# A change to a kernel

A Trainium2 kernel in raw Bass. Each change is traced through the code before it is run; then its result is given, and at the end why.

## The inputs

From the reference program:

~~~python
D_MODEL = 1024
BATCH = 1
SEQ = 512
DEPTH = 2
DEC_BATCH = 8
DEC_SEQ = 8
PAST_LEN = 2048
PAGE_SIZE = 128
HEAD_DIM = 64
N_MIXERS = 4
H_A = D_MODEL // (N_MIXERS * HEAD_DIM)
H_B = D_MODEL // (N_MIXERS * HEAD_DIM)
H_C = D_MODEL // (N_MIXERS * HEAD_DIM)
H_D = D_MODEL // (N_MIXERS * HEAD_DIM)
MIX_WIDTH = (H_A + H_B + H_C + H_D) * HEAD_DIM
DK_B = HEAD_DIM // 2
GLA_RANK = 16
GLA_TAU = 16.0
CHUNK = 64
Q_BLOCK = 128
ROPE_THETA = 500000.0
ROPE_DIMS = HEAD_DIM // 4
DILATIONS = ((128, 1), (512, 4), (2048, 16))
MAX_WINDOW = 2048
SB_BIAS_INIT = -6.0
D_FF = 2 * D_MODEL
EPS = 1e-6
PROJ_SIZES = (
    H_A * HEAD_DIM, H_A * HEAD_DIM, H_A * HEAD_DIM, H_A, H_A, H_A * HEAD_DIM,
    H_B * DK_B, H_B * DK_B, H_B * HEAD_DIM, H_B * HEAD_DIM, GLA_RANK,
    H_C * HEAD_DIM, H_C * HEAD_DIM, H_C * HEAD_DIM,
    H_D * HEAD_DIM, H_D * HEAD_DIM, H_D * HEAD_DIM,
)
N_IN = sum(PROJ_SIZES)
kernel_name = "hybrid_mlstm_gla_dilated_stickbreak_decoder_step"
~~~

The reference program's inputs, by name, type and shape:

~~~text
x_prompt: float32 [1, 512, 1024]
x_sample: float32 [8, 8, 1024]
cache_sb_k: float32 [2, 160, 128, 4, 64]
cache_sb_v: float32 [2, 160, 128, 4, 64]
page_table: int32 [8, 16]
cache_win_k: float32 [2, 8, 2048, 4, 64]
cache_win_v: float32 [2, 8, 2048, 4, 64]
state_mlstm_c: float32 [2, 8, 4, 64, 64]
state_mlstm_n: float32 [2, 8, 4, 64]
state_mlstm_m: float32 [2, 8, 4]
state_gla_s: float32 [2, 8, 4, 32, 64]
g_ffn1_pre: float32 [2, 1024]
w_ffn1_in: float32 [2, 1024, 4096]
w_ffn1_out: float32 [2, 2048, 1024]
g_ffn1_post: float32 [2, 1024]
g_mix_pre: float32 [2, 1024]
w_in: float32 [2, 1024, 3352]
b_ig: float32 [2, 4]
b_fg: float32 [2, 4]
g_head_a: float32 [2, 256]
w_gla_a2: float32 [2, 16, 128]
b_gla_a: float32 [2, 128]
g_head_b: float32 [2, 256]
b_sb: float32 [2, 4]
w_out: float32 [2, 1024, 1024]
g_mix_post: float32 [2, 1024]
g_ffn2_pre: float32 [2, 1024]
w_ffn2_in: float32 [2, 1024, 4096]
w_ffn2_out: float32 [2, 2048, 1024]
g_ffn2_post: float32 [2, 1024]
~~~

## The kernel

This version passes the check below. Parts that the changes do not touch are left out, as marked.

~~~python
from contextlib import ExitStack, contextmanager
import numpy as np
import concourse.bass as bass
from concourse import mybir
ALU = mybir.AluOpType
ACT = mybir.ActivationFunctionType
AX = mybir.AxisListType
F32 = mybir.dt.float32
I32 = mybir.dt.int32
F32R = mybir.dt.float32r
D_MODEL = 1024
SEQ = 512
DEPTH = 2
DEC_BATCH = 8
DEC_SEQ = 8
PAST_LEN = 2048
PAGE = 128
N_PAGES = PAST_LEN // PAGE
N_POOL = DEC_BATCH * N_PAGES * 5 // 4
# ... lines 20 to 31 left out
P = 128
# ... lines 33 to 37 left out
TILES = PT_TILES + 1
# ... lines 39 to 45 left out
NEAR = DILATIONS[1][0]
FAR_TILES = (PAST_LEN - NEAR) // (2 * P)
WIN_TILES = FAR_TILES + NEAR // P
UT = 4
SG = 4
GROUPS = DEC_BATCH // SG
# ... lines 52 to 54 left out
def constants():
    f = np.float32
    c = {}
    c["ident"] = np.eye(P, dtype=f)
    p = np.arange(P)
    u = np.arange(SEQ)
    def log_count(delta):
# ... lines 62 to 67 stand in the diff
    s = np.arange(NS)
    same = s[:, None] // DEC_SEQ == s[None, :] // DEC_SEQ
    ok = same & (s[None, :] >= s[:, None])
    c["s_turned_mask"] = np.where(ok, 0, NEG).astype(f)
    c["s_gla_mask"] = ok.astype(f)
    rs, rh, rq = p // (H * DEC_SEQ), p // DEC_SEQ % H, p % DEC_SEQ
    row = np.zeros((P, WIN_TILES * P), f)
    for t in range(WIN_TILES):
        if t < FAR_TILES:
            pos = t * 2 * P + p // 8 * 16 + p % 8
        else:
            pos = PAST_LEN - NEAR + (t - FAR_TILES) * P + p
        row[:, t * P:(t + 1) * P] = log_count(PAST_LEN + rq[:, None] - pos[None, :])
    c["s_win_mask"] = row
    g = np.arange(GROUPS)
    mine = (g[:, None, None] * SG + rs[None, :, None]) == (s // DEC_SEQ)[None, None, :]
# ... lines 84 to 96 left out
    c["keep_b"] = np.repeat(np.where(start, 0, 1)[None], P, 0).astype(f)
    q = np.arange(DEC_BATCH // 2)
    req = 2 * q[None, :] + (p // HD)[:, None]
    c["pair_tokens"] = (req[:, :, None] == (s // DEC_SEQ)[None, None, :]).astype(f)
    c["pair_last"] = ((req.T[None] * DEC_SEQ + DEC_SEQ - 1) == s[:, None, None]).astype(f)
    c["token_request"] = ((s // DEC_SEQ)[:, None] == np.arange(DEC_BATCH)[None, :]).astype(f)
    c["request_tokens"] = np.repeat(c["token_request"].T[None], P, 0).copy()
    c["gla_head"] = ((p // DK_B)[:, None] == np.arange(H)[None, :]).astype(f)
    c["gla_cols"] = np.repeat(c["gla_head"], HD, axis=1)
    inv = np.float32(THETA) ** (-np.arange(ROPE_HALF, dtype=f) / np.float32(ROPE_HALF))
    pos = np.concatenate([np.arange(SEQ), PAST_LEN + np.arange(NS) % DEC_SEQ, np.zeros(P - NS)]).astype(f)
    ang = (pos[:, None] * inv[None, :].astype(f)).astype(f)
    for name, fn in (("cos", np.cos), ("sin", np.sin)):
        c[name] = fn(ang).astype(f).reshape(TILES, P, ROPE_HALF).transpose(1, 0, 2).copy()
# ... lines 111 to 119 stand in the diff
        with st2:
            block = st2.enter_context(nc.Block())
            yield S, sb, block
        nums = sorted(s.num for s in S.values())
        while nums:
            run = 1
            while run < len(nums) and nums[run] == nums[0] + run:
                run += 1
            nc.all_engine_barrier(sems_to_clear=range(nums[0], nums[0] + run))
            nums = nums[run:]
# ... lines 130 to 145 left out
WEIGHT_SEMS = "raw_loaded0 raw_loaded1 w_hi w_lo chunk_done "
def weight_buffers(sb, raw=None):
    return dict(raw=raw if raw is not None else sb("w_raw", [P, 2, SLOT]),
                hi=sb("w_hi", [P, 2, SLOT], F32R), lo=sb("w_lo", [P, 2, SLOT], F32R))
# ... lines 150 to 162 left out
PRE_SEMS = "pre_gain_loaded rms_done inv_done normed turned h_hi h_lo "
def pre_buffers(sb, work):
    return dict(gain=sb("gain", [P, D_MODEL]), rms=sb("pre_rms", [P, TILES]), inv=sb("pre_inv", [P, TILES]),
                normed=work.rearrange("p (s n) -> p s n", s=2),
                hi=sb("h_hi", [P, KC, NT], F32R), lo=sb("h_lo", [P, KC, NT], F32R))
# ... lines 168 to 181 left out
def pre_vector(dve, E, S, W, B):
# ... lines 183 to 186 left out
    for t in range(TILES + 1):
        if t < TILES:
# ... lines 189 to 191 left out
            dve.scalar_tensor_tensor(B["normed"][:r, t % 2, :], E["x"][:r, t, :], B["inv"][:r, t:t + 1],
                                     B["gain"][:r, :], ALU.mult, ALU.mult).then_inc(S["normed"], 1)
# ... lines 194 to 213 left out
POST_SEMS = "post_gain_loaded half_done y_squares y_gained y_base y_rms y_inv added x_squares "
# ... lines 215 to 253 left out
    return dict(squares=sb("y_squares", [P, 2, TILES]), base=sb("y_base", [P, TILES]), rms=sb("y_rms", [P, TILES]),
                inv=sb("y_inv", [P, TILES]))
# ... lines 256 to 282 left out
def post_vector(dve, E, S, W, Y, y, gain, nk, base):
    for h in range(2):
# ... lines 285 to 288 left out
        for t, r in enumerate(ROWS):
            dve.wait_ge(S["y_squares"], TILES * h + t + 1)
            dve.tensor_tensor(y[:r, h, t * 512:(t + 1) * 512], E["ps"][:r, t, 0:512], gain[:r, h * 512:(h + 1) * 512],
                              ALU.mult).then_inc(S["y_gained"], 1)
            if h == 1:
# ... lines 294 to 298 left out
                dve.scalar_tensor_tensor(xt, y[:r, :, t * 512:(t + 1) * 512], Y["inv"][:r, t:t + 1], xt,
                                         ALU.mult, ALU.add).then_inc(S["added"], 1)
# ... lines 301 to 308 left out
def ffn(nc, E, l, name, g_pre, w_in, w_out, g_post):
    sems = PRE_SEMS + POST_SEMS + WEIGHT_SEMS + "unit_done silu_done a_done a_hi a_lo"
    WORK = 3 * D_MODEL
    with stage(nc, name, sems) as (S, sb, block):
# ... lines 313 to 325 left out
        def _(sp):
            sp.dma_start(B["gain"][:], layer_row(g_pre, l)).then_inc(S["pre_gain_loaded"], 16)
            def load(slot, n):
                dst = W["raw"][:, slot].rearrange("p (b c f) -> p b c f", b=2, c=KC)
                for b in range(2):
                    sp.dma_start(dst[:, b], w_v[:, b, :, bass.ds(n * P, P)]).then_inc(raw_sem(S, slot), 16)
            load(0, 0)
            load(1, 1)
            with sp.Fori(1, FF // 2) as i:
                for slot in range(2):
                    weight_room(sp, S, 2 * i + slot)
                    load(slot, 2 * i + slot)
            sp.wait_ge(S["normed"], TILES)
            sp.dma_start(B["gain"][:], layer_row(g_post, l)).then_inc(S["post_gain_loaded"], 16)
            post_sync(sp, S, W, w_out, l, FF, FF)
# ... lines 341 to 368 left out
        def _(act):
            pre_scalar(act, E, S, B, lambda n: split_scalar(act, S, W, n, n, 0, False))
            def two_chunks(i, first):
                for slot in range(2):
                    for half in range(2):
                        k = 2 * slot + half
                        if half == 0:
                            act.wait_ge(S["unit_done"], 2 * i + slot + 1)
                        else:
                            act.wait_ge(S["chunk_done"], 2 * i + slot + 1)
                        if not first:
                            act.wait_ge(S["a_lo"], 4 * i + k - 3)
                        act.activation(gate[:, k, :], E["ps"][:, 2 * k, 0:HALF], ACT.Silu).then_inc(S["silu_done"], 1)
                        act.wait_ge(S["a_done"], 4 * i + k + 1)
                        act.activation(a_part(a_hi, i, k), gate[:, k, :], ACT.Copy).then_inc(S["a_hi"], 1)
                    split_scalar(act, S, W, slot, 2 * i + slot + 2, i + 1, True)
            two_chunks(0, True)
            with act.Fori(1, FF // 2) as i:
                two_chunks(i, False)
            post_scalar(act, E, S, W, Y, y_scratch, x_scratch, FF, FF)
        @block.vector
        def _(dve):
            pre_vector(dve, E, S, W, B)
            with dve.Fori(0, FF // 2) as i:
                for slot in range(2):
                    for half in range(2):
                        k = 2 * slot + half
                        dve.wait_ge(S["silu_done"], 4 * i + k + 1)
                        dve.tensor_tensor(gate[:, k, :], gate[:, k, :], E["ps"][:, 2 * k + 1, 0:HALF],
                                          ALU.mult).then_inc(S["a_done"], 1)
                        dve.wait_ge(S["a_hi"], 4 * i + k + 1)
                        dve.tensor_tensor(a_part(a_lo, i, k), gate[:, k, :], a_part(a_hi, i, k).bitcast(F32),
                                          ALU.subtract).then_inc(S["a_lo"], 1)
                    split_vector(dve, S, W, slot, 2 * i + slot + 2)
            post_vector(dve, E, S, W, Y, y, B["gain"], FF, FF)
BLOCKS = (
# ... lines 405 to 417 left out
def project(nc, E, M, l, g_pre, w_in, O):
    sems = PRE_SEMS + WEIGHT_SEMS + "unit_done act_out dve_out ones_set"
    KH = KC // 2
    GATE_COL = W4
    with stage(nc, "pr", sems) as (S, sb, block):
# ... lines 423 to 425 left out
        units = []
# ... lines 427 to 436 left out
        chunks = 2 * len(BLOCKS)
        @block.sync
        def _(sp):
            sp.dma_start(B["gain"][:], layer_row(g_pre, l)).then_inc(S["pre_gain_loaded"], 16)
            for b, (kind, parts) in enumerate(BLOCKS):
                for hc in range(2):
# ... lines 443 to 447 left out
                    if b == 1:
                        (at, src, width), = parts
                        sp.dma_start(dst[:, :, at:at + width], w_v[:, cs, src:src + width]).then_inc(raw_sem(S, hc), 16)
                        for row, part, width in ((GATE_I, "ai", H), (GATE_F, "af", H), (LOWRANK, "blr", RANK)):
                            at = GATE_COL + row
                            sp.dma_start(dst[:, :, at:at + width], w_v[:, cs, COL[part]:COL[part] + width]).then_inc(
                                raw_sem(S, hc), 16)
                    else:
# ... lines 456 to 458 left out
                        for at, src, width in parts:
                            sp.dma_start(dst[:, :, at:at + width], w_v[:, cs, src:src + width]).then_inc(
# ... lines 461 to 516 left out
        def _(act):
            def split(n):
                act.wait_ge(raw_sem(S, n), raw_count(n))
                act.activation(W["hi"][:, n], W["raw"][:, n], ACT.Copy).then_inc(S["w_hi"], 1)
            pre_scalar(act, E, S, B, split)
            for n in range(2, chunks + 2):
                if n < chunks:
                    act.wait_ge(raw_sem(S, n % 2), raw_count(n))
                    act.wait_ge(S["chunk_done"], n - 1)
                    act.activation(W["hi"][:, n % 2], W["raw"][:, n % 2], ACT.Copy).then_inc(S["w_hi"], 1)
                if n % 2 == 1:
                    for u in numbers[(n - 2) // 2]:
                        if u % 2 == 0:
                            unit_wait(act, u)
                            for out, src, scale in copies(u):
                                ins = act.activation(out, src, ACT.Copy, scale=scale)
                            ins.then_inc(S["act_out"], 1)
        @block.vector
        def _(dve):
            dve.memset(M["VA"][:, :, :, HD:HD + 1], 1.0).then_inc(S["ones_set"], 1)
            pre_vector(dve, E, S, W, B)
            for n in range(2, chunks + 2):
                if n < chunks:
                    split_vector(dve, S, W, n % 2, n)
                if n % 2 == 1:
                    for u in numbers[(n - 2) // 2]:
                        if u % 2 == 1:
                            unit_wait(dve, u)
                            for out, src, scale in copies(u):
                                if scale == 1.0:
                                    ins = dve.tensor_copy(out, src)
                                else:
                                    ins = dve.tensor_scalar(out, src, scale, None, ALU.mult)
                            ins.then_inc(S["dve_out"], 1)
HEAD_SEMS = "squared ssq_done root_done root_inv_done head_scaled head_gated head_turned head_out "
def head_vector(dve, S, B, h, gate):
    n = len(PARTS)
    for rs, ts in PARTS:
        dve.tensor_tensor(B["sq"][rs, ts], h[rs, ts], h[rs, ts], ALU.mult).then_inc(S["squared"], 1)
    dve.wait_ge(S["squared"], n)
    for rs, ts in PARTS:
        dve.tensor_reduce(B["ssq"][rs, ts, :], B["sq"][rs, ts].rearrange("p t (h d) -> p t h d", h=H), AX.X,
                          ALU.add).then_inc(S["ssq_done"], 1)
# ... lines 560 to 563 left out
    for rs, ts in PARTS:
        hv = h[rs, ts].rearrange("p t (h d) -> p t h d", h=H)
        dve.tensor_tensor(hv, hv, B["ssq"][rs, ts, :].unsqueeze(3).to_broadcast(list(hv.shape)),
                          ALU.mult).then_inc(S["head_scaled"], 1)
    dve.wait_ge(S["head_scaled"], n)
    for rs, ts in PARTS:
        dve.tensor_tensor(h[rs, ts], h[rs, ts], gate[rs, ts], ALU.mult).then_inc(S["head_gated"], 1)
# ... lines 571 to 578 left out
        for pair in range(2):
# ... lines 580 to 586 left out
        for pair in range(2):
# ... lines 588 to 591 left out
    return dict(sq=sb("sq", [P, TILES, W4]), ssq=sb("ssq", [P, TILES, H]))
def mlstm(nc, E, M, l, I, O, C):
    sems = HEAD_SEMS + ("consts state bias gains dve_step act_step pe_step dve_to_act act_to_dve dve_to_pe "
# ... lines 595 to 598 left out
    with stage(nc, "ml", sems) as (S, sb, block):
# ... lines 600 to 688 left out
        units = [(h, c) for h in range(H) for c in range(TILES)]
# ... lines 690 to 891 left out
def gla(nc, E, M, l, I, O, C):
    NCH = SEQ // CHUNK
    sems = HEAD_SEMS + ("consts params states cleared dve_step low_ready pre_done pre_out y_ready act_to_dve "
# ... lines 895 to 897 left out
    with stage(nc, "gl", sems) as (S, sb, block):
# ... lines 899 to 931 left out
        def chunks(x):
# ... lines 933 to 935 left out
        def _(sp):
            for dst, n in ((keep, "keep_b"), (mask, "gla_mask"), (s_mask, "s_gla_mask"), (head, "gla_head"),
                           (head_cols, "gla_cols"), (req_tok, "request_tokens"), (tok_req, "token_request")):
                sp.dma_start(dst[:], C[n]).then_inc(S["consts"], 16)
            sp.dma_start(w2[:], I["w_gla_a2"][bass.ds(l, 1)].rearrange("o r n -> (o r) n")).then_inc(S["params"], 16)
            sp.dma_start(bias[:], layer_col(I["b_gla_a"], l)).then_inc(S["params"], 16)
            sp.dma_start(gain[:], layer_row(I["g_head_b"], l)).then_inc(S["params"], 16)
            sp.wait_ge(S["cleared"], 2)
            for h in range(H):
                sp.dma_start(s_state[h * DK_B:(h + 1) * DK_B, :, h * HD:(h + 1) * HD],
                             I["state_gla_s"][bass.ds(l, 1), :, h].rearrange("o r d e -> d (o r) e")).then_inc(S["states"], 16)
            n = 0
            sp.wait_ge(S["state_new"], NCH)
            for h in range(H):
                sp.dma_start(O["p_gla_s"][bass.ds(l, 1), 0, h].rearrange("o d e -> (o d) e"),
                             state[h * DK_B:(h + 1) * DK_B, NCH, h * HD:(h + 1) * HD]).then_inc(S["stored"], 16)
            sp.wait_ge(S["s_state_new"], DEC_BATCH)
            for h in range(H):
                sp.dma_start(O["s_gla_s"][bass.ds(l, 1), :, h].rearrange("o r d e -> d (o r) e"),
                             s_state[h * DK_B:(h + 1) * DK_B, :, h * HD:(h + 1) * HD]).then_inc(S["stored"], 16)
            sp.wait_ge(S["stored"], 16 * 2 * H)
        @block.vector
        def _(dve):
            step = stepper(dve, S["dve_step"])
            dve.memset(state[:, 0, :], 0.0).then_inc(S["cleared"], 1)
            dve.memset(s_state[:], 0.0).then_inc(S["cleared"], 1)
# ... lines 962 to 965 left out
            for half in range(2):
                dve.tensor_scalar(y[:, half * HALF:(half + 1) * HALF], ps[:, half, 0:HALF], bias[:, 0:1], None,
                                  ALU.add).then_inc(S["y_ready"], 1)
# ... lines 969 to 980 left out
            for n, (dst, x, e) in enumerate(((qi, BQ, y), (qq, BQ, e1), (kk, BK, mid), (kd, BK, rest))):
                dve.wait_ge(S["exps_done"], n + 1)
                dve.tensor_tensor(dst[:], M["TR"][:, x, :], e[:], ALU.mult).then_inc(S["factors_ready"], 1)
# ... lines 984 to 986 left out
            def spread_query(t):
# ... lines 988 to 990 left out
                dve.tensor_tensor(qh[:, t % 2, :, 0:r], qq[:, tok(t)].unsqueeze(1).to_broadcast([P, H, r]),
                                  head[:].unsqueeze(2).to_broadcast([P, H, r]), ALU.mult).then_inc(S["query_ready"], 1)
            spread_query(0)
            for t, r in enumerate(ROWS):
# ... lines 995 to 1000 left out
                dve.tensor_tensor(att[:r, t % 2, :, 0:r], ps[:r, t % 2, 0:H * r].rearrange("p (h t) -> p h t", h=H),
                                  mk.unsqueeze(1).to_broadcast([r, H, r]), ALU.mult).then_inc(S["att_ready"], 1)
                dve.wait_ge(S["keys_turned"], t + 1)
                dve.tensor_copy(kdt[:r, t, :], ps[:r, 2 + t % 2, 0:P]).then_inc(S["keys_ready"], 1)
                if t < PT_TILES:
                    for j in range(2):
# ... lines 1007 to 1009 left out
                        dve.scalar_tensor_tensor(state[:, c + 1, :], state[:, c, :], whole[:, c:c + 1], upd[:],
                                                 ALU.mult, ALU.add).then_inc(S["state_new"], 1)
                        dve.wait_ge(S["state_new"], c + 1)
            dve.tensor_tensor(s_qi[:], qi[:, SEQ:NT].unsqueeze(1).to_broadcast([P, DEC_BATCH, NS]), req_tok[:],
                              ALU.mult).then_inc(S["s_query_ready"], 1)
            dve.wait_ge(S["keys_ready"], TILES)
            dve.tensor_tensor(s_kd[:], kdt[:NS, PT_TILES, :].unsqueeze(1).to_broadcast([NS, DEC_BATCH, P]),
                              tok_req[:].unsqueeze(2).to_broadcast([NS, DEC_BATCH, P]), ALU.mult).then_inc(S["s_keys_ready"], 1)
            dve.wait_ge(S["out_done"], TILES)
            for s in range(DEC_BATCH):
                dve.wait_ge(S["s_update_done"], s + 1)
                step(dve.tensor_tensor(upd[:], ps[:, 4 + s % 2, 0:W4], head_cols[:], ALU.mult))
                dve.scalar_tensor_tensor(s_state[:, s, :], s_state[:, s, :], whole[:, NCH + s:NCH + s + 1], upd[:],
                                         ALU.mult, ALU.add).then_inc(S["s_state_new"], 1)
# ... lines 1024 to 1055 left out
        def _(pe):
# ... lines 1057 to 1073 left out
            for t, r in enumerate(ROWS):
# ... lines 1075 to 1090 left out
                if t < PT_TILES:
                    for j in range(2):
# ... lines 1093 to 1095 left out
                        else:
                            pe.wait_ge(S["cleared"], 1)
# ... lines 1098 to 1114 left out
def rotary(nc, E, M, l, O, C):
    with stage(nc, "ro", "consts dve_step turned_q turned_k act_out dve_out rotated") as (S, sb, block):
# ... lines 1117 to 1120 left out
        def _(sp):
            sp.dma_start(cos[:], C["cos"]).then_inc(S["consts"], 16)
            sp.dma_start(sin[:], C["sin"]).then_inc(S["consts"], 16)
        @block.vector
        def _(dve):
# ... lines 1126 to 1143 left out
            for n in range(2 * TILES):
                t, pair = n // 2, n % 2
                dve.wait_ge(S["turned_k"], n + 1)
                dve.tensor_copy(M["CKT"][:, pair, tok(t)], E["ps"][:, 2 + n % 2, 0:ROWS[t]]).then_inc(S["dve_out"], 1)
        @block.scalar
        def _(act):
            for n in range(2 * TILES):
                t, pair = n // 2, n % 2
                act.wait_ge(S["turned_q"], n + 1)
                act.activation(M["CQT"][:, pair, tok(t)], E["ps"][:, n % 2, 0:ROWS[t]], ACT.Copy,
                               scale=QK_SCALE).then_inc(S["act_out"], 1)
        @block.tensor
        def _(pe):
            pe.wait_ge(S["rotated"], 4)
            for n in range(2 * TILES):
                t, pair = n // 2, n % 2
                r = ROWS[t]
                if n >= 2:
                    pe.wait_ge(S["act_out"], n - 1)
                    pe.wait_ge(S["dve_out"], 3 * TILES + n - 1)
                pe.transpose(E["ps"][:, n % 2, 0:r], M["CQK"][:r, t, pair * P:(pair + 1) * P],
                             E["ident"][:r, :r]).then_inc(S["turned_q"], 1)
                pe.transpose(E["ps"][:, 2 + n % 2, 0:r], M["CQK"][:r, t, W4 + pair * P:W4 + (pair + 1) * P],
                             E["ident"][:r, :r]).then_inc(S["turned_k"], 1)
def prompt_attention(nc, E, M, l, kind, qT, kT, v, chunk, I, O, C):
    sems = ("consts scores_done z_ready maxima negated sums_done inverse act_step dve_step scanned a_ready "
            "turned pt_act pt_dve out_done out_copied stored")
    window = kind == "window"
    with stage(nc, "pw" if window else "pd", sems) as (S, sb, block):
# ... lines 1173 to 1183 left out
        def _(sp):
            sp.dma_start(mask[:], C["win_mask" if window else "strict_mask"]).then_inc(S["consts"], 16)
            if not window:
                sp.dma_start(bias[:], layer_row(I["b_sb"], l)).then_inc(S["consts"], 16)
            if window:
                n = 0
                for src, pn, sn in ((M["DKV"][:, :, 0:W4], "p_sb_k", "s_sb_k"), (M["DKV"][:, :, W4:], "p_sb_v", "s_sb_v"),
                                    (M["CV"][:], "p_win_v", "s_win_v"), (M["CQK"][:, :, W4:], "p_win_k", "s_win_k")):
                    po = O[pn][bass.ds(l, 1)].rearrange("o b (t p) h d -> p (o b t) (h d)", p=P)
                    so = O[sn][bass.ds(l, 1)].rearrange("o b t h d -> (o b t) (h d)")
                    sp.dma_start(po, src[:, 0:PT_TILES, :]).then_inc(S["stored"], 16)
                    sp.dma_start(so, src[:NS, PT_TILES, :]).then_inc(S["stored"], 16)
                    n += 2
                sp.wait_ge(S["stored"], 16 * n)
# ... lines 1198 to 1230 left out
        def _(dve):
# ... lines 1232 to 1234 left out
            for i in range(PT_TILES):
# ... lines 1236 to 1239 left out
                if window:
                    dve.tensor_tensor(z[:, :, 0:w], ps[:, 0:H, 0:w],
                                      mask[:, SEQ - w:SEQ].unsqueeze(1).to_broadcast([P, H, w]), ALU.add).then_inc(S["z_ready"], 1)
                    dve.wait_ge(S["z_ready"], i + 1)
                    step(dve.tensor_reduce(mx[:], z[:, :, 0:w], AX.X, ALU.max))
                    dve.tensor_scalar(mx[:], mx[:], -1.0, None, ALU.mult).then_inc(S["negated"], 1)
                    dve.wait_ge(S["sums_done"], H * (i + 1))
                    step(dve.reciprocal(total[:], total[:]))
                    dve.tensor_tensor(z[:, :, 0:w], z[:, :, 0:w], total[:].unsqueeze(2).to_broadcast([P, H, w]),
                                      ALU.mult).then_inc(S["a_ready"], 1)
                else:
                    dve.tensor_tensor(z[:, :, 0:w], ps[:, 0:H, 0:w], bias[:, 0:H].unsqueeze(2).to_broadcast([P, H, w]),
                                      ALU.add).then_inc(S["z_ready"], 1)
                    dve.wait_ge(S["z_ready"], i + 1)
                    dve.tensor_tensor(z[:, :, w - P:w], z[:, :, w - P:w], mask[:].unsqueeze(1).to_broadcast([P, H, P]),
                                      ALU.add).then_inc(S["maxima"], 1)
# ... lines 1256 to 1269 left out
        def _(act):
            act.preload_act_table_set("natural_log_exp_and_others")
            for i in range(PT_TILES):
# ... lines 1273 to 1293 left out
                for pair in range(2):
                    act.wait_ge(S["out_done"], H * i + 2 * pair + 2)
                    act.activation(M["mixT"][:, chunk + pair, i * P:(i + 1) * P], ps[:, 6 + pair, 0:P],
                                   ACT.Copy).then_inc(S["out_copied"], 1)
SLOTS = 4
# ... lines 1299 to 1303 left out
def side_plan():
    passes, units, chunks = [], [], []
    nth = {"stick": 0, "window": 0}
    for p, (kind, g) in enumerate(SIDE_ORDER):
        window = kind == "window"
# ... lines 1309 to 1324 left out
        passes.append(dict(kind=kind, window=window, g=g, unit0=unit0, end=end, chunk0=first, chunks=len(groups),
                           row=nth["window"] if window else None))
# ... lines 1327 to 1373 left out
    return dict(passes=passes, units=units, chunks=chunks, turn_at=turn_at, value_at=value_at, ends=ends, ticks=ticks,
                events=events, scored=scored, valued=valued)
def sample_attention(nc, E, M, l, I, C):
    ps = E["ps"]
    DQT, DKT = M["TR"][:, DQ:DQ + 2, :], M["TR"][:, DK:DK + 2, :]
    G = side_plan()
    passes, units, chunks = G["passes"], G["units"], G["chunks"]
    U, NP_ = len(units), len(G["passes"])
    ev_a, ev_b = G["events"]["a"], G["events"]["b"]
    ROW = WIN_TILES * P + NS
    def chunk_scored(c):
        return G["scored"]["new", c["m"]] if c["new"] else G["scored"]["unit", c["unit0"] + len(c["tiles"]) - 1]
    def chunk_valued(c):
        return G["valued"]["new", c["m"]] if c["new"] else G["valued"]["unit", c["unit0"] + len(c["tiles"]) - 1]
    def weighed_at(t, lag):
        return [c for c in chunks if not c["window"] and c["tick"] + lag == t]
    def rows_at(t, lag):
        return [q for q in passes if q["window"] and chunks[q["chunk0"] + q["chunks"] - 1]["tick"] + lag == t]
# ... lines 1392 to 1399 stand in the diff
        zs = sb("zs", [P, Z_SLOTS, UT * P])
        f = sb("f", [P, Z_SLOTS, UT * P])
        zw = sb("zw", [P, GROUPS, ROW])
        one = sb("one", [P, 1])
        win_mask = sb("win_mask", [P, WIN_TILES * P])
        pT = sb("pT", [P, 2, UT * P])
        new_mask = sb("new_mask", [P, 2, GROUPS, NS])
        head_cols = sb("head_cols", [P, W4])
        gather = sb("gather", [P, SG * DEC_SEQ])
# ... lines 1409 to 1423 left out
        def load_unit(sp, values, n):
            m, i, t = units[n]
            c = chunks[m]
            buf, sem = (vn, vsem[n % SLOTS]) if values else (kn, ksem[n % SLOTS])
            slot = buf[:, n % SLOTS]
            if c["window"]:
                cache = I["cache_win_v"] if values else I["cache_win_k"]
                rows_ = cache[bass.ds(l, 1), SG * c["g"]:SG * c["g"] + SG].rearrange("o j r n d -> (o j) r (n d)")
                if t < FAR_TILES:
                    src = rows_[:, t * 2 * P:(t + 1) * 2 * P, :].rearrange("j (a b) x -> j a b x", b=16)
                    for j in range(SG):
                        sp.dma_start(slot[:, j], src[j, :, 0:8]).then_inc(sem, 16)
                else:
                    r0 = PAST_LEN - NEAR + (t - FAR_TILES) * P
                    sp.dma_start(slot, rows_[:, r0:r0 + P, :].rearrange("j p x -> p j x")).then_inc(sem, 16)
            else:
                cache = I["cache_sb_v"] if values else I["cache_sb_k"]
                at = (c["g"] * N_PAGES + t) * SG
                _, pages = nc.values_load_multi_w_load_instructions(
                    E["pages"][0:1, at:at + SG], engines=(sp.engine,), min_val=0, max_val=DEPTH * N_POOL - 1,
                    skip_runtime_bounds_check_because="the page table numbers pages of the pool")
# ... lines 1445 to 1453 stand in the diff
                             (gather[:], "gather_rows"), (pair_head[:], "pair_head"), (bias_rows[:], "bias_rows"),
                             (win_mask[:], "s_win_mask")):
                sp.dma_start(dst, C[src]).then_inc(S["consts"], 16)
# ... lines 1457 to 1467 stand in the diff
                    if n is not None and n + SLOTS < U:
# ... lines 1469 to 1481 stand in the diff
                        pe.wait_ge(S["free_" + name], e - len(banks) + 1)
                    for j in range(SG):
                        mm = pe.transpose(ps[:, banks[e % len(banks)], j * P:(j + 1) * P],
                                          kn[:, n % SLOTS, j, pair * P:(pair + 1) * P], E["ident"][:])
                    mm.then_inc(S["turned_" + name], 1)
            def score_room(m):
                if m >= len(SCORE_BANKS):
                    pe.wait_ge(S["z_ready"], m - len(SCORE_BANKS) + 1)
            def score_unit(n):
                m, i, t = units[n]
                p = chunks[m]["p"]
                pe.wait_ge(S["free_a"], ev_a["k", n] + 1)
                pe.wait_ge(S["free_b"], ev_b["k", n] + 1)
                if i == 0:
                    score_room(m)
                for pair in range(2):
# ... lines 1498 to 1504 stand in the diff
                m = c["m"]
                kT = M["CKT"] if c["window"] else DKT
                score_room(m)
                for pair in range(2):
                    for j in range(SG):
                        mm = pe.matmul(ps[32 * j:32 * j + 32, SCORE_BANKS[m % len(SCORE_BANKS)], 0:NS],
                                       qb[:, c["p"], pair, j].rearrange("p h q -> p (h q)"), kT[:, pair, SEQ:NT],
                                       start=(pair == 0), stop=(pair == 1), tile_position=(0, 32 * j),
                                       skip_group_check=True)
                mm.then_inc(S["scores_done"], 1)
            def turn_weights(c):
                name, events, banks = ("a", ev_a, TURN_A) if c["m"] % 2 == 0 else ("b", ev_b, TURN_B)
                e = events["p", c["m"]]
                if c["window"]:
                    pe.wait_ge(S["row_ready"], passes[c["p"]]["row"] + 1)
# ... lines 1520 to 1529 left out
            def value_unit(m, n):
                c = chunks[m]
                name, events = ("a", ev_a) if m % 2 == 0 else ("b", ev_b)
                pe.wait_ge(S["free_" + name], events["p", m] + 1)
                first = c["first"] and (n is None or n == c["unit0"])
                if first and c["p"] > 0:
                    pe.wait_ge(S["rows_ready"], c["p"])
                if n is None:
                    v_new = M["CV"][:NS, PT_TILES, :] if c["window"] else M["DKV"][:NS, PT_TILES, W4:]
                    mm = pe.matmul(ps[:, OUT_BANK, 0:W4], pT[:NS, m % 2, 0:P], v_new, start=first, stop=c["last"],
# ... lines 1540 to 1546 stand in the diff
                                       start=first, stop=c["last"] and i == len(c["tiles"]) - 1, skip_group_check=True,
                                       tile_position=(0, 32 * j))
                mm.then_inc(S["out_units"], 1)
            def gather_rows(p):
                pe.wait_ge(S["rows_ready"], p + 1)
                if p >= 1:
                    pe.wait_ge(S["out_copied"], p)
                for pair in range(2):
                    mm = pe.matmul(ps[:, GATHER_BANK, pair * 32:pair * 32 + 32], rows[:, pair * P:(pair + 1) * P],
# ... lines 1556 to 1577 left out
        def _(act):
            act.preload_act_table_set("natural_log_exp_and_others")
            def copy_keys(n):
# ... lines 1581 to 1584 left out
                act.activation(kt[:, n % 2, 0], ps[:, TURN_A[e % len(TURN_A)], :], ACT.Copy).then_inc(S["free_a"], 1)
            def copy_weights(c):
# ... lines 1587 to 1589 left out
                if m >= 2:
                    act.wait_ge(S["out_units"], chunk_valued(chunks[m - 2]))
                act.activation(pT[:r, m % 2, 0:w], ps[:r, TURN_A[e % len(TURN_A)], 0:w], ACT.Copy).then_inc(S["free_a"], 1)
            for t in range(G["ticks"]):
                if t < U:
                    copy_keys(t)
                for q in rows_at(t, 1):
                    act.wait_ge(S["negated"], q["row"] + 1)
# ... lines 1598 to 1615 left out
                if t - 1 in G["ends"]:
                    p = G["ends"][t - 1]
                    q = passes[p]
                    chunk, at = (4 if q["window"] else 6), SEQ + SG * DEC_SEQ * q["g"]
# ... lines 1620 to 1624 left out
        def _(dve):
# ... lines 1626 to 1629 left out
            for p, q in enumerate(passes):
                qT = M["CQT"] if q["window"] else DQT
                for pair in range(2):
                    qv = qT[:, pair, SEQ + 32 * q["g"]:SEQ + 32 * q["g"] + 32].rearrange("p (s q) -> p s q", q=DEC_SEQ)
                    dve.tensor_tensor(qb[:, p, pair], qv.unsqueeze(2).to_broadcast([P, SG, H, DEC_SEQ]),
                                      pair_head[:, pair, :].unsqueeze(1).unsqueeze(3).to_broadcast([P, SG, H, DEC_SEQ]),
                                      ALU.mult).then_inc(S["q_ready"], 1)
            dve.wait_ge(S["bias_ready"], 1)
            dve.wait_ge(S["ones_ready"], 1)
            def copy_keys(n):
                e = ev_b["k", n]
                dve.wait_ge(S["turned_b"], e + 1)
                if n >= 2:
                    dve.wait_ge(S["scores_done"], G["scored"]["unit", n - 2])
                dve.tensor_copy(kt[:, n % 2, 1], ps[:, TURN_B[e % len(TURN_B)], :]).then_inc(S["free_b"], 1)
            def copy_weights(c):
                m, e = c["m"], ev_b["p", c["m"]]
                r, w = (P, c["width"]) if not c["new"] else (NS, P)
                dve.wait_ge(S["turned_b"], e + 1)
                if m >= 2:
                    dve.wait_ge(S["out_units"], chunk_valued(chunks[m - 2]))
                dve.tensor_copy(pT[:r, m % 2, 0:w], ps[:r, TURN_B[e % len(TURN_B)], 0:w]).then_inc(S["free_b"], 1)
            def take(c):
# ... lines 1653 to 1659 left out
                else:
                    if c["stick"] >= Z_SLOTS:
                        before = next(x for x in chunks if x["stick"] == c["stick"] - Z_SLOTS)["m"]
                        dve.wait_ge(S["turned_a" if before % 2 == 0 else "turned_b"],
# ... lines 1664 to 1669 left out
            for t in range(G["ticks"]):
                if t < U:
                    copy_keys(t)
                for c in weighed_at(t, 1):
                    s, w = c["stick"], c["width"]
                    dve.wait_ge(S["ln_done"], s + 1)
                    dve.scalar_tensor_tensor(f_of(c), z_of(c), 0.0, f_of(c), ALU.max, ALU.add).then_inc(S["f_done"], 1)
                    dve.wait_ge(S["f_done"], s + 1)
                    carried = 0.0 if c["first"] else f[:, (s - 1) % Z_SLOTS, 0:1]
                    dve.tensor_tensor_scan(f_of(c)[:, ::-1], one[:, 0:1].to_broadcast([P, w]), f_of(c)[:, ::-1], carried,
                                           ALU.mult, ALU.add).then_inc(S["sum_done"], 1)
# ... lines 1681 to 1685 left out
                for q in rows_at(t, 0):
                    dve.wait_ge(S["z_ready"], q["chunk0"] + q["chunks"])
                    dve.tensor_reduce(mx[:, q["g"]:q["g"] + 1], zw[:, q["g"]], AX.X, ALU.max).then_inc(S["maxed"], 1)
                    dve.wait_ge(S["maxed"], q["row"] + 1)
                    dve.tensor_scalar(mx[:, q["g"]:q["g"] + 1], mx[:, q["g"]:q["g"] + 1], -1.0, None,
                                      ALU.mult).then_inc(S["negated"], 1)
# ... lines 1692 to 1694 left out
                if t in G["ends"]:
                    p = G["ends"][t]
                    q = passes[p]
                    if q["window"]:
                        dve.wait_ge(S["row_ready"], q["row"] + 1)
                        dve.reciprocal(total[:, q["g"]:q["g"] + 1], total[:, q["g"]:q["g"] + 1]).then_inc(S["inv_done"], 1)
                        dve.wait_ge(S["inv_done"], q["row"] + 1)
                    dve.wait_ge(S["out_units"], chunk_valued(chunks[q["chunk0"] + q["chunks"] - 1]))
                    if p >= 1:
                        dve.wait_ge(S["gathered"], p)
                    if q["window"]:
                        dve.scalar_tensor_tensor(rows[:], ps[:, OUT_BANK, 0:W4], total[:, q["g"]:q["g"] + 1], head_cols[:],
                                                 ALU.mult, ALU.mult).then_inc(S["rows_ready"], 1)
# ... lines 1708 to 1714 stand in the diff
        hi = sb("mix_hi", [P, KC, NT], F32R)
        lo = sb("mix_lo", [P, KC, NT], F32R)
        gain = sb("gain", [P, D_MODEL])
        Y = post_buffers(sb)
        Y["scale"], Y["eps"] = 1.0 / D_MODEL, EPS
        turned = M["TR"][:].rearrange("p m n -> p (m n)")
        y = turned[:, 0:2 * TILES * 512].rearrange("p (h n) -> p h n", h=2)
# ... lines 1722 to 1724 left out
        def _(sp):
            sp.dma_start(gain[:], layer_row(I["g_mix_post"], l)).then_inc(S["post_gain_loaded"], 16)
            post_sync(sp, S, W, I["w_out"], l, KC, 0)
        @block.tensor
        def _(pe):
            pe.wait_ge(S["mix_lo"], KC)
            post_tensor(pe, E, S, W, hi, lo, KC, 0)
        @block.scalar
        def _(act):
            split_scalar(act, S, W, 0, 0, 0, False)
            split_scalar(act, S, W, 1, 1, 0, False)
            for c in range(KC):
                act.activation(hi[:, c], M["mixT"][:, c], ACT.Copy).then_inc(S["mix_hi"], 1)
            post_scalar(act, E, S, W, Y, y_scratch, x_scratch, KC, 0)
        @block.vector
        def _(dve):
            split_vector(dve, S, W, 0, 0)
            split_vector(dve, S, W, 1, 1)
            for c in range(KC):
                dve.wait_ge(S["mix_hi"], c + 1)
                dve.tensor_tensor(lo[:, c], M["mixT"][:, c], hi[:, c].bitcast(F32), ALU.subtract).then_inc(S["mix_lo"], 1)
            post_vector(dve, E, S, W, Y, y, gain, KC, 0)
def mixing(nc, E, l, I, O, C):
    with ExitStack() as ctx:
        def sb(n, shape, dt=F32):
            return ctx.enter_context(nc.sbuf_tensor(n, shape, dt))
# ... lines 1751 to 1758 left out
        mlstm(nc, E, M, l, I, O, C)
        gla(nc, E, M, l, I, O, C)
        rotary(nc, E, M, l, O, C)
        DQT, DKT = M["TR"][:, DQ:DQ + 2, :], M["TR"][:, DK:DK + 2, :]
        prompt_attention(nc, E, M, l, "window", M["CQT"], M["CKT"], M["CV"], 4, I, O, C)
        prompt_attention(nc, E, M, l, "stick", DQT, DKT, M["DKV"][:, :, W4:], 6, I, O, C)
        sample_attention(nc, E, M, l, I, C)
        output(nc, E, M, l, I)
def program(nc, I, O, C):
    with ExitStack() as ctx:
        def sb(n, shape, dt=F32):
            return ctx.enter_context(nc.sbuf_tensor(n, shape, dt))
        E = dict(
# ... lines 1772 to 1780 stand in the diff
                sp.dma_start(E["x"][:NS, PT_TILES, :], I["x_sample"].rearrange("b t n -> (b t) n")).then_inc(S["loaded"], 16)
                sp.dma_start(E["ident"][:], C["ident"]).then_inc(S["loaded"], 16)
                for g in range(GROUPS):
# ... lines 1784 to 1794 stand in the diff
                act.wait_ge(S["cleared"], 1)
                for t, r in enumerate(ROWS):
                    if t > 0:
                        act.wait_ge(S["squares_done"], t)
                    act.activation(scratch[:r], E["x"][:r, t, :], ACT.Square,
                                   accum_out=E["sumsq"][:r, t:t + 1]).then_inc(S["squares_done"], 1)
        with nc.Fori(0, DEPTH) as l:
            ffn(nc, E, l, "f1", I["g_ffn1_pre"], I["w_ffn1_in"], I["w_ffn1_out"], I["g_ffn1_post"])
            mixing(nc, E, l, I, O, C)
            ffn(nc, E, l, "f2", I["g_ffn2_pre"], I["w_ffn2_in"], I["w_ffn2_out"], I["g_ffn2_post"])
        with stage(nc, "end", "stored") as (S, _sb, block):
            @block.sync
            def _(sp):
                sp.dma_start(O["y_prompt"].rearrange("b (t p) n -> p (b t) n", p=P), E["x"][:, 0:PT_TILES, :]).then_inc(S["stored"], 16)
                sp.dma_start(O["y_sample"].rearrange("b t n -> (b t) n"), E["x"][:NS, PT_TILES, :]).then_inc(S["stored"], 16)
                sp.wait_ge(S["stored"], 32)
# ... lines 1811 to 1826 left out
def kernel(**inputs):
# ... lines 1828 to 1830 left out
    arrays, I, O, C = {}, {}, {}, {}
    for name in INPUTS:
        a = np.ascontiguousarray(inputs[name])
        arrays[f"in_{name}"] = a
        I[name] = nc.dram_tensor(f"in_{name}", a.shape, mybir.dt.from_np(a.dtype), kind="ExternalInput").ap()
    for name, a in constants().items():
        arrays[f"const_{name}"] = a
        C[name] = nc.dram_tensor(f"const_{name}", a.shape, F32, kind="ExternalInput").ap()
    for name, shape in OUTPUTS.items():
        O[name] = nc.dram_tensor(f"out_{name}", shape, F32, kind="ExternalOutput").ap()
# ... lines 1841 to 1843 left out
~~~

## The check

Each version is built for the chip and then run in the instruction-level simulator with its race detector on. The run must end, and the outputs must be finite and agree with the reference within bounds. A version can fail by a data race, a semaphore race, a deadlock, NaN or inf, wrong values, a read of memory that it has not written, or a refusal by the build. The simulator fills memory that was never written with NaN and refuses most reads of bytes that still belong to an earlier tile. The race detector takes semaphore waits and drains, with what follows from them, as order. Queue order serves between TensorE's matmuls and transposes, except in the row-tile case below; on another engine it does not order a compute instruction's write after an earlier compute instruction's read, whatever the distance. It also counts as data races, when nothing orders them, two engines on one PSUM bank and 32-partition quadrant, reads included; two matmuls from different row tiles of one tiling mode into one bank and quadrant; and two Pool instructions in which different Q7 cores both read or both write the same 16 partitions, the cores being counted from each operand's start partition. A wait on an engine's compute instruction covers its earlier compute instructions. Most reads of SBUF or PSUM bytes last written under another tensor's name are refused, padding included.

## Change 1, to the kernel above

~~~diff
--- before.py
+++ after.py
@@ -62,6 +62,7 @@
         n = sum(((delta >= 0) & (delta <= w) & (delta % d == 0)).astype(np.int64) for w, d in DILATIONS)
         return np.where(n > 0, np.log(np.maximum(n, 1)), NEG).astype(f)
     c["win_mask"] = log_count(p[:, None] + (SEQ - P) - u[None, :])
+    c["lane"] = (p % (P // SG))[:, None].astype(f)
     c["strict_mask"] = np.where(p[:, None] > p[None, :], 0, NEG).astype(f)
     c["turned_mask"] = np.where(p[None, :] >= p[:, None], 0, NEG).astype(f)
     c["gla_mask"] = ((p[None, :] >= p[:, None]) & (p[None, :] // CHUNK == p[:, None] // CHUNK)).astype(f)
@@ -111,9 +112,9 @@
     return c
 RESIDENT = ("ident",)
 @contextmanager
-def stage(nc, name, sems):
+def stage(nc, name, sems, kept=None):
     with ExitStack() as st:
-        S = dict(**{s: st.enter_context(nc.semaphore(f"{name}_{s}")) for s in sems.split()})
+        S = dict(**{s: st.enter_context(nc.semaphore(f"{name}_{s}")) for s in sems.split()}, **(kept or {}))
         st2 = ExitStack()
         def sb(n, shape, dt=F32):
             return st.enter_context(nc.sbuf_tensor(f"{name}_{n}", shape, dt))
@@ -1392,8 +1393,9 @@
     sems = ("consts bias_loaded k0 k1 k2 k3 v0 v1 v2 v3 q_ready bias_turned bias_ready turned_a turned_b free_a free_b "
             "scores_done z_ready maxed negated abs_done exp_done ln_done f_done sum_done scanned a_ready row_ready inv_done "
             "out_units rows_ready gathered out_copied ones_ready pages_moved")
-    with stage(nc, "sa", sems) as (S, sb, block):
+    with stage(nc, "sa", sems, E["page_sems"]) as (S, sb, block):
         ksem, vsem = (S["k0"], S["k1"], S["k2"], S["k3"]), (S["v0"], S["v1"], S["v2"], S["v3"])
+        pagesem = (S["page0"], S["page1"], S["page2"], S["page3"])
         kn = sb("kn", [P, SLOTS, SG, W4])
         vn = sb("vn", [P, SLOTS, SG, W4])
         kt = sb("kt", [P, 2, 2, SG * P])
@@ -1445,9 +1447,27 @@
                 for j, page in enumerate(pages):
                     src = cache.rearrange("l q n h d -> (l q) n (h d)")[bass.ds(page, 1)].rearrange("o n x -> (o n) x")
                     sp.dma_start(slot[:, j], src).then_inc(sem, 16)
-        def landed(n):
-            near = [chunks[units[x][0]]["window"] and units[x][2] >= FAR_TILES for x in range(n % SLOTS, n + 1, SLOTS)]
-            return 16 * sum(1 if x else SG for x in near)
+        def gather_pages(pool, n):
+            m, i, t = units[n]
+            cache = I["cache_sb_k"].rearrange("l q (r i) h d -> (l q r) (i h d)", i=SG)
+            at = chunks[m]["g"] * N_PAGES + t
+            pool.indirect_dma_start(kn[:, n % SLOTS].rearrange("p i x -> p (i x)"), None, cache,
+                                    bass.IndirectOffsetOnAxis(ap=E["page_rows"][:, at:at + 1], axis=0)
+                                    ).then_inc(pagesem[n % SLOTS], 16)
+        def keys_of(n, pair, j):
+            if chunks[units[n][0]]["window"]:
+                return kt[:, n % 2, pair, j * P:(j + 1) * P]
+            return kt[:, n % 2, pair].rearrange("d (i j p) -> d j p i", i=SG, j=SG)[:, j]
+        def landed(values, n):
+            mine = [units[x][2] >= FAR_TILES for x in range(n % SLOTS, n + 1, SLOTS)
+                    if chunks[units[x][0]]["window"]]
+            pages = sum(not chunks[units[x][0]]["window"] for x in range(n % SLOTS, n + 1, SLOTS))
+            return 16 * (sum(1 if near else SG for near in mine) + (SG * pages if values else 0))
+        def keys_landed(pe, n):
+            if chunks[units[n][0]]["window"]:
+                pe.wait_ge(ksem[n % SLOTS], landed(False, n))
+            else:
+                pe.wait_ge(pagesem[n % SLOTS], 16 * (n // SLOTS + 1))
         @block.sync
         def _(sp):
             for dst, src in ((new_mask[:, 0], "s_win_new"), (new_mask[:, 1], "s_sb_new"), (head_cols[:], "head_cols"),
@@ -1457,11 +1477,9 @@
             sp.dma_start(b[:], layer_col(I["b_sb"], l)).then_inc(S["bias_loaded"], 16)
             nc.disable_value_cache = True
             for n in range(SLOTS):
-                load_unit(sp, False, n)
-            for n in range(SLOTS):
                 load_unit(sp, True, n)
             for t in range(G["ticks"]):
-                if t + SLOTS < U:
+                if t + SLOTS < U and chunks[units[t + SLOTS][0]]["window"]:
                     sp.wait_ge(S["turned_b"], ev_b["k", t] + 1)
                     load_unit(sp, False, t + SLOTS)
                 for m, n in G["value_at"].get(t, ()):
@@ -1469,13 +1487,20 @@
                         sp.wait_ge(S["out_units"], G["valued"]["unit", n])
                         load_unit(sp, True, n + SLOTS)
             nc.disable_value_cache = False
+        @block.gpsimd
+        def _(pool):
+            for n in range(U):
+                if not chunks[units[n][0]]["window"]:
+                    if n >= SLOTS:
+                        pool.wait_ge(S["turned_b"], ev_b["k", n - SLOTS] + 1)
+                    gather_pages(pool, n)
         @block.tensor
         def _(pe):
             pe.wait_ge(S["consts"], 16 * 7)
             pe.wait_ge(S["bias_loaded"], 16)
             pe.matmul(ps[:, GATHER_BANK, 64:65], bias_rows[:], b[:], start=True, stop=True).then_inc(S["bias_turned"], 1)
             def turn_keys(n):
-                pe.wait_ge(ksem[n % SLOTS], landed(n))
+                keys_landed(pe, n)
                 for pair, (name, events, banks) in enumerate((("a", ev_a, TURN_A), ("b", ev_b, TURN_B))):
                     e = events["k", n]
                     if e >= len(banks):
@@ -1498,7 +1523,7 @@
                     for j in range(SG):
                         mm = pe.matmul(ps[32 * j:32 * j + 32, SCORE_BANKS[m % len(SCORE_BANKS)], i * P:(i + 1) * P],
                                        qb[:, p, pair, j].rearrange("p h q -> p (h q)"),
-                                       kt[:, n % 2, pair, j * P:(j + 1) * P], start=(pair == 0), stop=(pair == 1),
+                                       keys_of(n, pair, j), start=(pair == 0), stop=(pair == 1),
                                        tile_position=(0, 32 * j), skip_group_check=True)
                 mm.then_inc(S["scores_done"], 1)
             def score_new(c):
@@ -1540,7 +1565,7 @@
                                    skip_group_check=True)
                 else:
                     i = n - c["unit0"]
-                    pe.wait_ge(vsem[n % SLOTS], landed(n))
+                    pe.wait_ge(vsem[n % SLOTS], landed(True, n))
                     for j in range(SG):
                         mm = pe.matmul(ps[32 * j:32 * j + 32, OUT_BANK, 0:W4],
                                        pT[:, m % 2, i * P + 32 * j:i * P + 32 * j + 32], vn[:, n % SLOTS, j, :],
@@ -1708,7 +1733,8 @@
                     else:
                         dve.tensor_tensor(rows[:], ps[:, OUT_BANK, 0:W4], head_cols[:], ALU.mult).then_inc(S["rows_ready"], 1)
             dve.tensor_scalar(E["pages"][:], E["pages"][:], N_POOL, None, ALU.add).then_inc(S["pages_moved"], 1)
-            dve.wait_ge(S["pages_moved"], 1)
+            dve.tensor_scalar(E["page_rows"][:], E["page_rows"][:], N_POOL * PAGE // SG, None, ALU.add).then_inc(S["pages_moved"], 1)
+            dve.wait_ge(S["pages_moved"], 2)
 def output(nc, E, M, l, I):
     with stage(nc, "ou", POST_SEMS + WEIGHT_SEMS + "mix_hi mix_lo") as (S, sb, block):
         W = weight_buffers(sb)
@@ -1772,9 +1798,13 @@
             x=sb("x", [P, TILES, D_MODEL]),
             ident=sb("ident", [P, P]), sumsq=sb("sumsq", [P, TILES]), eps=sb("eps", [P, 1]),
             pages=sb("pages", [1, DEC_BATCH * N_PAGES], I32),
+            page_rows=sb("page_rows", [P, GROUPS * N_PAGES], I32),
             ps=ctx.enter_context(nc.psum_tensor("ps", [P, 8, 512], F32)))
-        with stage(nc, "start", "loaded cleared squares_done") as (S, stage_sb, block):
+        E["page_sems"] = {f"page{x}": ctx.enter_context(nc.semaphore(f"page{x}")) for x in range(SLOTS)}
+        with stage(nc, "start", "loaded cleared squares_done rows_loaded widened") as (S, stage_sb, block):
             scratch = stage_sb("scratch", [P, D_MODEL])
+            lane = stage_sb("lane", [P, 1])
+            wide = stage_sb("wide", [P, GROUPS * N_PAGES])
             @block.sync
             def _(sp):
                 sp.dma_start(E["x"][:, 0:PT_TILES, :], I["x_prompt"].rearrange("b (t p) n -> p (b t) n", p=P)).then_inc(S["loaded"], 16)
@@ -1784,11 +1814,22 @@
                     for j in range(SG):
                         at = E["pages"][0:1, g * SG * N_PAGES:(g + 1) * SG * N_PAGES].rearrange("o (t j) -> o t j", j=SG)
                         sp.dma_start(at[:, :, j], I["page_table"][SG * g + j:SG * g + j + 1, :], allow_slow_non_contiguous=True).then_inc(S["loaded"], 16)
+                for g in range(GROUPS):
+                    for j in range(SG):
+                        row = I["page_table"][SG * g + j:SG * g + j + 1, :].rearrange("o n -> (o n)")
+                        sp.dma_start(E["page_rows"][32 * j:32 * j + 32, g * N_PAGES:(g + 1) * N_PAGES],
+                                     row.partition_broadcast(32)).then_inc(S["rows_loaded"], 16)
+                sp.dma_start(lane[:], C["lane"]).then_inc(S["rows_loaded"], 16)
                 sp.wait_ge(S["loaded"], 48 + 16 * DEC_BATCH)
+                sp.wait_ge(S["rows_loaded"], 16 * DEC_BATCH + 16)
             @block.vector
             def _(dve):
                 dve.memset(E["sumsq"][:], 0.0).then_inc(S["cleared"], 1)
                 dve.memset(E["eps"][:], EPS)
+                dve.wait_ge(S["rows_loaded"], 16 * DEC_BATCH + 16)
+                dve.tensor_copy(wide[:], E["page_rows"][:]).then_inc(S["widened"], 1)
+                dve.wait_ge(S["widened"], 1)
+                dve.tensor_scalar(E["page_rows"][:], wide[:], PAGE // SG, lane[:, 0:1], ALU.mult, ALU.add)
             @block.scalar
             def _(act):
                 act.wait_ge(S["loaded"], 48 + 16 * DEC_BATCH)
~~~

### Trace

1. The hunks, in order.
- `constants` gains `c["lane"]`, shape [128, 1], value p % 32.
- `stage` takes `kept`, a dict merged into S, so kept semaphores join the clearing list.
- `sample_attention` opens its stage with `E["page_sems"]` and names `pagesem`.
- `gather_pages`, `keys_of`, `landed(values, n)` and `keys_landed` are new.
- SP loses the first four key loads and loads keys only for window units.
- A Pool block issues the stick gathers into `kn`, raising page0..page3.
- PE uses `keys_landed`, `keys_of` and `landed(True, n)`.
- DVE adds 5120 to `E["page_rows"]` and waits for 2.
- `program` adds `page_rows` [128, 32] int32, four outer semaphores, and in the start stage `lane`, `wide`, nine DMAs and the DVE arithmetic.

2. Index values in the start stage. For g, j the DMA writes partitions 32j..32j+31, columns 16g..16g+15, from page-table row 4g+j. Eight DMAs cover all 128 partitions and 32 columns; the ninth fills `lane`. The full count is 16·8+16 = 144, and DVE waits for exactly 144 before `tensor_copy(wide, page_rows)`. `widened` is then waited for, so the fp32 copy has landed before `tensor_scalar` reads it, and its read of `page_rows` is over before the overwrite. The result is page·32 + p % 32, below 10240, exact in fp32. `lane` is an fp32 [P, 1] pointer beside an immediate, legal on DVE. All new bytes are written under their own names.

3. Does the final start `tensor_scalar`, which has no increment, reach Pool in order? The stage end calls `nc.all_engine_barrier`, and the later stages have DVE increments that other engines await and further barriers, before stage "sa". A wait on a later DVE instruction covers the earlier one. It closes.

4. Gather mapping. The cache viewed as `(l q r) (i h d)` with i = 4 has r = 32 rows per page, each 4·256 = 1024 elements. Partition p = 32j+r fetches row page_j·32 + r, meaning tokens 4r..4r+3 of request j. The destination row is `kn[:, slot]` flattened to 4·256 = 1024 elements: equal. The column `at` = g·16+t matches the layout of step 2. The largest row in layer 1 is 5120+5119 = 10239, inside 2·160·32 = 10240. N_POOL·PAGE//SG = 160·128/4 = 5120, the right layer step. The gather is issued from GpSimd, as the Trainium skill's DMA page requires for indirect transfers.

5. Column order of the keys. `turn_keys` transposes `kn[:, slot, i, pair*P:...]` into bank columns i·128 + (32j+r). The copies keep that order in `kt`. `keys_of` splits `(i j p)` with i = 4, j = 4, p = 32, reorders to d j p i and picks j. Column number p·4+i then reads offset i·128+32j+p, which holds token 4p+i. For token 0: offset 32j; token 1: 128+32j; token 127: 3·128+32j+31. Token order is natural, so scores, masks and the unchanged natural-order values in `vn` agree. For windows the old slice remains, with `kn[:, slot, j]` still loaded by request.

6. Is the moving operand legal? It is [128, 32, 4] with element steps 1 and 128, all partitions from dim 0, 128 columns for an output of 128 columns. The steps stay inside the `kt` row (at most 511 within the pair). Only its rank differs from the output. No rule of the Trainium skill forbids this; the builder's shape check is not printed. By element count it fits.

7. Slot reuse in `kn`. Gathers 0..3 go at once. Gather 4 waits `turned_b` for unit 0; PE raises it after the b transposes, which follow the a transposes in order. The Trainium skill's TensorE page says matmuls start and complete in program order, so both reads are over. Gather 31 waits on unit 27 likewise. The first window load into a slot waits on `ev_b["k", t]` through SP, and PE reached that point after its wait on the gather. Write-after-read and write-after-write are both ordered.

8. Page semaphore counts. With stick units first, slot n % 4 gets one gather per four units, and PE waits 16·(n//4+1): 16 for 0..3, 32 for 4..7, 128 for 28..31. Gather n+4 cannot issue until PE passed gather n, so only one is in flight per semaphore. No two increments compete.

9. What if a window pass comes before some stick pass? Then n//SLOTS+1 would exceed the gathers, and keys for units 0..3 could lack a load. `SIDE_ORDER` is in the lines left out, so this cannot be settled. The printed formula presumes all stick passes first, and the removed prologue that units 0..3 are stick; nothing printed contradicts either.

10. `landed`. Take two stick passes of 16 units, then window units of 6 far and 4 near tiles. Unit 32, slot 0, keys: one far unit gives 64, four DMAs. Values: eight pages in slot 0 add 4·8·16 = 512, plus 64 gives 576, matching four DMAs per page unit. Unit 38, near, slot 2: unit 34 is far and gives 64, unit 38 gives 16, total 80. These match `load_unit`.

11. Could SP or Pool block each other? SP no longer waits on key turns for stick units; value reloads wait `out_units`, which depend on gathers by Pool and the first four value loads, already issued. Pool waits only on PE. No cycle appears.

12. Semaphore clearing. The stage clears runs built from S, with page0..page3 as separate numbers; the run loop accepts gaps. PE waited for the last value of each before its closing work, so no late increment crosses the barrier. Layer 1 starts from 0.

13. `page_rows` update against gather reads. DVE reaches it after waiting on the last `out_units`, which follows PE's scores and therefore every page wait. Completed gathers have read their offsets. The update is in place on int32 with values below 2^24. The next layer's Pool reads come after the barrier. It closes.

14. Space grows by 128 B resident, plus about 132 B in the start stage. Two more producers share nothing else: Pool runs no compute, so Q7 overlap does not arise.

15. Weighing. No certain fault stands. The riskiest new access is the gather into a reused `kn` slot, closed by `pool.wait_ge(S["turned_b"], ev_b["k", n - SLOTS] + 1)`. The leftover risks are the hidden pass order, which would give a hang, and the builder's view of the three-dimensional operand. The forecast is a pass.

Verdict before the run: it passes the check (chance of passing: 79 in 100).

### Result

The version failed with a semaphore race.

~~~text
SemaphoreRace: Pool (I-9521) drains, which waits for semaphore $100 page0 to reach 256, the software DGE's count for the DMAs it queued on it, but the semaphore is at 128 after being decremented or cleared without a dma_reset: on hardware Pool is still waiting (dma_reset the semaphore before clearing it).
~~~

## Trying a fix

The message says that Pool's drain expects `page0` at 256, the running count of the software DGE, while the semaphore holds 128 after a clear without a reset. Two stick passes make `GROUPS * N_PAGES` = 32 gathers, eight per slot, so each layer adds 16·8 = 128. `stage` merges `kept` into S, and `nums` is built from all of `S.values()`, so the closing barrier clears page0 to page3. The DGE keeps its 128; layer 1 makes that 256 against 128. Step 12 checked only late increments, not this count. A DGE reset can precede the clear, as the message puts it, or the semaphores can survive it. The outer semaphores suit the second: keep all four out of the clear and raise PE's page wait by 128 per layer.

~~~diff
--- before.py
+++ after.py
@@ -122,5 +122,5 @@
             block = st2.enter_context(nc.Block())
             yield S, sb, block
-        nums = sorted(s.num for s in S.values())
+        nums = sorted(s.num for key, s in S.items() if key not in (kept or {}))
         while nums:
             run = 1
@@ -1468,5 +1468,5 @@
                 pe.wait_ge(ksem[n % SLOTS], landed(False, n))
             else:
-                pe.wait_ge(pagesem[n % SLOTS], 16 * (n // SLOTS + 1))
+                pe.wait_ge(pagesem[n % SLOTS], (16 * GROUPS * N_PAGES // SLOTS) * l + 16 * (n // SLOTS + 1))
         @block.sync
         def _(sp):
~~~

Each page semaphore now runs to 128 in layer 0 and 256 in layer 1, as the DGE counts. PE waits for 16 to 128, then 144 to 256, so no old count satisfies a new wait. The new risk is the use of `l`, the all-engine loop value, in a PE wait; inner loops already wait on such expressions. The four semaphores end nonzero, and a later fault may still hide. A pass is likelier than not. Chance of passing: 77 in 100.

The patched version passed the check.

The run confirms that leaving the four semaphores out of the clear removes the error; the raised PE wait keeps layer 1 from passing on layer 0's count. The patched version was not run on a chip. It cures the fault, keeps the gathers as they were and adds no wait. It gives up the stage's clearing of page0 to page3, which end the layer loop at 256; whether the left-out lines reset them before another launch cannot be seen. "Two stick passes" rests on the left-out `SIDE_ORDER`.

## Why change 1 failed

The deciding rule comes from the message: the software DGE counts what it queued on a semaphore, and a clear without a `dma_reset` leaves that count standing. The Trainium skill's DMA page says that a DMA's semaphore must be 0 at first use. Before the change the key loads went out on SP through the hardware DGE, so the stage could clear their semaphores. The message says that Pool would still be waiting on hardware, which means a hang there; not run.

The trace in hindsight. Step 12 went wrong at "Layer 1 starts from 0.": that holds for the semaphore's value, but not for the software DGE's count. It checked only the semaphore's value and late increments, and never asked whether the software DGE keeps a count of its own. Step 15's "No certain fault stands" was false for the same reason.

Apart from the rule that the message gives, the printed code held every piece: `pool.indirect_dma_start(...)` on Pool, `**(kept or {})` in `stage`, `sems_to_clear`, and a layer loop with `DEPTH` = 2. Step 8 had even computed the 128, yet no step carried it into the second layer.

The leftover risks in step 15 did not materialise. The builder accepted the operand of `keys_of`, since the run reached the simulator. The pass order doubted in step 9 is untouched by the repair, and the patched version passes.

To carry over. When a change moves DMAs to the Pool queue inside a stage that clears or decrements their semaphores, and the semaphores are used again, as in a loop, check that the semaphores reach their full count and are `dma_reset` before the clear, or that they are left out of the clear and the waits rise with each trip. Trace the DGE's count, not only the semaphore's value, through the second trip.
